# A change to a kernel

A Trainium2 kernel in Tile. Each change is traced through the code before it is run; then its result is given, and at the end why.

## The inputs

From the reference program:

~~~python
D_MODEL = 1024
BATCH = 1
SEQ = 256
DEPTH = 2
GRID_W = 64
BLOCK = 128
EPS = 1e-6
RET_HEADS = 4
RET_DIM = 64
RET_W = RET_HEADS * RET_DIM
LRU_BLOCKS = 4
LRU_BLOCK_DIM = 64
LRU_W = LRU_BLOCKS * LRU_BLOCK_DIM
LRU_CONV = 4
LRU_C = 8.0
ATT_HEADS = 8
ATT_KV_HEADS = 2
ATT_GROUP = ATT_HEADS // ATT_KV_HEADS
ATT_DIM = 64
ATT_W = ATT_HEADS * ATT_DIM
KV_W = ATT_KV_HEADS * ATT_DIM
ROPE_BASE = 10000.0
MIX_W = RET_W + LRU_W + ATT_W
IN_W = 4 * RET_W + 2 * LRU_W + ATT_W + 2 * KV_W
PEER_HEADS = 8
PEER_KEYS = 128
PEER_EXPERTS = PEER_KEYS * PEER_KEYS
PEER_HALF = 128
PEER_QDIM = 2 * PEER_HALF
PEER_TOPK = 16
PEER_CHUNK = 128
kernel_name = "hybrid_ret_lru_gqa_peer_encoder"
_drawn_inputs = setup_inputs
def setup_inputs(seed: int = 0) -> dict:
    key = jax.random.key(seed)
    ks = jax.random.split(key, 24)
    L, D = DEPTH, D_MODEL
    f32 = jnp.float32
    nrm = lambda k, shape, s: jax.random.normal(k, shape, f32) * s
    x = nrm(ks[0], (BATCH, SEQ, D), 1.0)
    ln1_w = 1.0 + nrm(ks[1], (L, D), 0.01)
    w_in = nrm(ks[2], (L, D, IN_W), D ** -0.5)
    base = jnp.log(1.0 - 2.0 ** (-5.0 - jnp.arange(RET_HEADS, dtype=f32)))
    ret_log_decay = base[None, None, :] * (1.0 + nrm(ks[3], (L, 2, RET_HEADS), 0.05))
    ret_gn_w = 1.0 + nrm(ks[4], (L, RET_W), 0.01)
    lru_conv_w = nrm(ks[5], (L, LRU_CONV, LRU_W), LRU_CONV ** -0.5)
    lru_conv_b = nrm(ks[6], (L, LRU_W), 0.01)
    lru_gate_w = nrm(ks[7], (L, 2, 2, LRU_BLOCKS, LRU_BLOCK_DIM, LRU_BLOCK_DIM), LRU_BLOCK_DIM ** -0.5)
    lru_gate_b = nrm(ks[8], (L, 2, 2, LRU_W), 0.01)
    a_c = jax.random.uniform(ks[9], (L, 2, LRU_W), f32, 0.9, 0.999)
    a0 = a_c ** (1.0 / LRU_C)
    lru_lambda = jnp.log(a0) - jnp.log1p(-a0)
    attn_q_norm = 1.0 + nrm(ks[10], (L, ATT_DIM), 0.01)
    attn_k_norm = 1.0 + nrm(ks[11], (L, ATT_DIM), 0.01)
    w_out = nrm(ks[12], (L, MIX_W, D), (2.0 * MIX_W) ** -0.5)
    ln2_w = 1.0 + nrm(ks[13], (L, D), 0.01)
    peer_wq = nrm(ks[14], (L, D, PEER_HEADS * PEER_QDIM), D ** -0.5)
    peer_keys = nrm(ks[15], (L, PEER_HEADS, 2, PEER_KEYS, PEER_HALF), PEER_HALF ** -0.5)
    peer_u = nrm(ks[16], (L, PEER_EXPERTS, D), D ** -0.5)
    peer_v = nrm(ks[17], (L, PEER_EXPERTS, D), D ** -0.5)
    lnf_w = 1.0 + nrm(ks[18], (D,), 0.01)
    return {"x": x, "ln1_w": ln1_w, "w_in": w_in, "ret_log_decay": ret_log_decay,
            "ret_gn_w": ret_gn_w, "lru_conv_w": lru_conv_w, "lru_conv_b": lru_conv_b,
            "lru_gate_w": lru_gate_w, "lru_gate_b": lru_gate_b, "lru_lambda": lru_lambda,
            "attn_q_norm": attn_q_norm, "attn_k_norm": attn_k_norm, "w_out": w_out,
            "ln2_w": ln2_w, "peer_wq": peer_wq, "peer_keys": peer_keys, "peer_u": peer_u,
            "peer_v": peer_v, "lnf_w": lnf_w}
def setup_inputs(seed=0):
    import zlib
    import numpy as np
    out = dict(_drawn_inputs(seed))
    spreads = {}
    factors = {'ln1_w': 7.085,
     'ret_gn_w': 8.0,
     'lru_gate_b': 8.0,
     'attn_q_norm': 8.0,
     'attn_k_norm': 8.0,
     'ln2_w': 8.0,
     'peer_wq': 2.716,
     'peer_keys': 2.721,
     'peer_u': 3.024,
     'peer_v': 2.724,
     'lnf_w': 5.813}
    for name, (base, spread) in spreads.items():
        noise = np.random.default_rng([zlib.crc32(name.encode()), seed]).standard_normal(out[name].shape)
        drawn = base * np.exp(spread * noise) if base else spread * noise
        out[name] = __import__('jax').numpy.asarray(drawn.astype(out[name].dtype))
    for name, factor in factors.items():
        out[name] = (out[name] * factor).astype(out[name].dtype)
    return out
~~~

## The kernel

This version passes the check below.

~~~python
from contextlib import ExitStack
import numpy as np
import concourse.bass as bass
import concourse.tile as tile
from concourse import mybir
from concourse._compat import with_exitstack
F32 = mybir.dt.float32
F32R = mybir.dt.float32r
BF16 = mybir.dt.bfloat16
U32 = mybir.dt.uint32
AF = mybir.ActivationFunctionType
ALU = mybir.AluOpType
AX = mybir.AxisListType
PSUM = bass.MemoryType.PSUM
P = 128
D = 1024
T = 256
NT = 2
DEPTH = 2
EPS = 1e-6
ND = D // P
RH = 4
HD = 64
NK = 128
PH = 8
TOPK = 16
MUL, ADD, SUB, POW, EQ = ALU.mult, ALU.add, ALU.subtract, ALU.pow, ALU.is_equal
BIG = 3.0e38
GC = 0.7978845608028654
GA = 0.044715
SW = 64
CG = 104
NR = 11
TB = 8
VP = (0, 1)
UP = (0, 1)
B_H0, B_H1, B_Y0 = 2.2, 2.4, 2.0
def constants():
    f = np.float32
    ident = np.eye(P, dtype=f)
    t = np.arange(T, dtype=f)
    lin = np.linspace(0.0, 1.0, HD // 2, dtype=f)
    ret_inv = (f(1.0) / np.power(f(10000.0), lin, dtype=f)).astype(f)
    ang = (t[:, None] * ret_inv[None, :]).astype(f)
    ang = np.concatenate([ang, ang], -1)
    rc, rs = np.cos(ang).astype(f), np.sin(ang).astype(f)
    rs[:, :32] *= -1
    n = HD // 4
    ax_inv = np.power(f(10000.0), (-np.arange(n, dtype=f) / f(n)).astype(f), dtype=f)
    rows = (np.arange(T) // 64).astype(f)
    cols = (np.arange(T) % 64).astype(f)
    ar = (rows[:, None] * ax_inv[None]).astype(f)
    ac = (cols[:, None] * ax_inv[None]).astype(f)
    aa = np.concatenate([ar, ar, ac, ac], -1)
    acs, asn = np.cos(aa).astype(f), np.sin(aa).astype(f)
    asn[:, 0:16] *= -1
    asn[:, 32:48] *= -1
    rope = np.stack([rc, rs, acs, asn], 1).reshape(NT, P, 4, HD).transpose(1, 0, 2, 3)
    j = np.arange(T)[:, None]
    i = np.arange(T)[None, :]
    mn = np.stack([np.maximum(i - j, 0), np.maximum(j - i, 0)], 0).astype(f)
    mn = mn.reshape(2, NT, P, T).transpose(2, 0, 1, 3)
    iota = np.broadcast_to(np.arange(P, dtype=f), (P, P))
    return {
        "c_ident": np.ascontiguousarray(ident),
        "c_rope": np.ascontiguousarray(rope),
        "c_mn": np.ascontiguousarray(mn),
        "c_iota": np.ascontiguousarray(iota),
    }
class Side:
    def __init__(self):
        self.q = []
        self.debt = 0.0
    def add(self, gen):
        self.q.append(gen)
    def adv(self, us):
        self.debt += us
        while self.q and self.debt > 0:
            try:
                self.debt -= next(self.q[0])
            except StopIteration:
                self.q.pop(0)
        if not self.q:
            self.debt = 0.0
    def flush(self):
        self.adv(1e9)
@with_exitstack
def trunk(ctx, tc, x, ln1_w, w_in, ret_log_decay, ret_gn_w, lru_conv_w, lru_conv_b, lru_gate_w,
          lru_gate_b, lru_lambda, attn_q_norm, attn_k_norm, w_out, ln2_w, peer_wq, peer_kt,
          peer_ut, peer_v, lnf_w, c_ident, c_rope, c_mn, c_iota, out, layers=DEPTH, do_peer=True):
    nc = tc.nc
    V, A, G, TE = nc.vector, nc.scalar, nc.gpsimd, nc.tensor
    cp = ctx.enter_context(tc.tile_pool(name="cp", bufs=1))
    sp = ctx.enter_context(tc.tile_pool(name="sp", bufs=2))
    ps = ctx.enter_context(tc.tile_pool(name="ps", bufs=2, space=PSUM))
    side = Side()
    def acc_tile():
        return ps.tile([P, 512], F32, tag="acc", bufs=4, name="acc")
    def tr_tile():
        return ps.tile([P, 512], F32, tag="tr", bufs=2, name="tr")
    def hd_tile():
        return ps.tile([P, 512], F32, tag="hd", bufs=2, name="hd")
    def raw_tile():
        return sp.tile([P, D], F32, tag="raw", bufs=5, name="raw")
    def hl_tiles():
        return (sp.tile([P, D], F32R, tag="hi", bufs=3, name="hi"),
                sp.tile([P, D], F32R, tag="lo", bufs=3, name="lo"))
    def split(src, hi, lo, lo_eng=None):
        A.activation(hi, src, AF.Copy)
        (lo_eng or V).tensor_sub(lo, src, hi.bitcast(F32))
    xs = cp.tile([P, NT, D], F32, name="xs")
    nc.sync.dma_start(xs, x.rearrange("b (n p) d -> p (b n) d", p=P))
    ident = cp.tile([P, P], F32, name="ident")
    nc.scalar.dma_start(ident, c_ident)
    rope = cp.tile([P, NT, 4, HD], F32, name="rope")
    nc.scalar.dma_start(rope, c_rope)
    iota = cp.tile([P, P], F32, name="iota")
    nc.scalar.dma_start(iota, c_iota)
    mhalf = cp.tile([P, 32], F32, name="mhalf")
    V.memset(mhalf, -0.5)
    lg = cp.tile([P, DEPTH * 2 * RH], F32, name="lg")
    nc.scalar.dma_start(lg, ret_log_decay.rearrange("l d h -> (l d h)").unsqueeze(0)
                        .to_broadcast([P, DEPTH * 2 * RH]))
    def norm_rows(wrow, tt, dst):
        sq = raw_tile()
        st = sp.tile([P, 2], F32, tag="nst", bufs=4, name="nst")
        A.activation(sq, xs[:, tt], AF.Square, accum_out=st[:, 0:1])
        V.tensor_scalar(st[:, 1:2], st[:, 0:1], 1.0 / D, EPS, op0=MUL, op1=ADD)
        rs = sp.tile([P, 1], F32, tag="nrs", bufs=4, name="nrs")
        G.tensor_tensor(rs, st[:, 1:2], mhalf[:, :1], op=POW)
        V.scalar_tensor_tensor(dst, xs[:, tt], rs, wrow, op0=MUL, op1=MUL)
    def norm_T(w, hiT, loT):
        wb = raw_tile()
        nc.scalar.dma_start(wb, w.unsqueeze(0).to_broadcast([P, D]))
        for tt in range(NT):
            xn = raw_tile()
            norm_rows(wb, tt, xn)
            for hf in range(2):
                pt = tr_tile()
                for k in range(4):
                    c = hf * 4 + k
                    TE.transpose(pt[:, k * P:(k + 1) * P], xn[:, c * P:(c + 1) * P], ident)
                pv = pt.rearrange("p (k t) -> p k t", k=4)
                o = (slice(None), slice(hf * 4, hf * 4 + 4), slice(tt * P, (tt + 1) * P))
                split(pv, hiT[o], loT[o])
    def three(o, lh, ll, rh, rl, first, last, skip=False):
        TE.matmul(o, lh, rh, start=first, stop=False, skip_group_check=skip)
        TE.matmul(o, lh, rl, start=False, stop=False, skip_group_check=skip)
        TE.matmul(o, ll, rh, start=False, stop=last, skip_group_check=skip)
    hT = cp.tile([P, ND, T], F32R, name="hT")
    lT = cp.tile([P, ND, T], F32R, name="lT")
    iotT = cp.tile([P, P, TB], BF16, name="iotT")
    pcol = cp.tile([P, 2, DEPTH * 11], F32, name="pcol")
    hgb = cp.tile([P, 2, DEPTH, 4], F32, name="hgb")
    c2 = cp.tile([P, 2, DEPTH, 2], F32, name="c2")
    def setup():
        V.tensor_copy(iotT, iota.unsqueeze(2).to_broadcast([P, P, TB]))
        prow = cp.tile([P, 2 * P], F32, name="prow")
        V.memset(prow, 0.0)
        for l in range(DEPTH):
            nc.scalar.dma_start(prow[l * NR:l * NR + 4], lru_conv_w[l])
            nc.scalar.dma_start(prow[l * NR + 4:l * NR + 5], lru_conv_b[l:l + 1])
            nc.scalar.dma_start(prow[l * NR + 5:l * NR + 9], lru_gate_b[l].rearrange("a b c -> (a b) c"))
            nc.scalar.dma_start(prow[l * NR + 9:l * NR + 11], lru_lambda[l])
        for ct in range(2):
            pt = tr_tile()
            TE.transpose(pt[:, :P], prow[:, ct * P:(ct + 1) * P], ident)
            V.tensor_copy(pcol[:, ct], pt[:, :DEPTH * NR])
        NL = 2 * DEPTH * 2
        lam = cp.tile([P, 2, DEPTH, 2], F32, name="lam")
        for l in range(DEPTH):
            V.tensor_copy(lam[:, :, l], pcol[:, :, l * NR + 9:l * NR + 11])
            V.tensor_scalar(hgb[:, :, l], pcol[:, :, l * NR + 5:l * NR + 9], 0.5, None, op0=MUL)
        lamf = lam.rearrange("p a b c -> p (a b c)")
        lt = [cp.tile([P, NL], F32, name=f"lt{i}") for i in range(5)]
        V.scalar_tensor_tensor(lt[0], lamf, -1.0, lamf, op0=MUL, op1=ALU.max)
        A.activation(lt[1], lt[0], AF.Exp, scale=-1.0)
        V.tensor_scalar(lt[2], lt[1], 2.0, None, op0=ADD)
        V.reciprocal(lt[2], lt[2])
        V.tensor_mul(lt[1], lt[1], lt[2])
        V.tensor_mul(lt[2], lt[1], lt[1])
        V.memset(lt[3], 1.0 / 15.0)
        for c in (13, 11, 9, 7, 5, 3, 1):
            V.tensor_mul(lt[3], lt[3], lt[2])
            V.tensor_scalar(lt[3], lt[3], 1.0 / c, None, op0=ADD)
        V.scalar_tensor_tensor(lt[3], lt[3], 2.0, lt[1], op0=MUL, op1=MUL)
        V.tensor_scalar(lt[4], lamf, -1.0, 0.0, op0=MUL, op1=ALU.max)
        V.tensor_add(lt[3], lt[3], lt[4])
        V.tensor_scalar(c2.rearrange("p a b c -> p (a b c)"), lt[3], 2.0, None, op0=MUL)
    def mix(l, mp, ms):
        mixH = mp.tile([P, ND, T], F32R, name="mixH")
        mixL = mp.tile([P, ND, T], F32R, name="mixL")
        gwt = mp.tile([P, 2, 4, P], F32, name="gwt")
        G.memset(gwt, 0.0)
        gsrc = lru_gate_w[l].rearrange("d g n k m -> n k (d g) m")
        for n in range(4):
            q = (n % 2) * 64
            nc.scalar.dma_start(gwt[q:q + 64, n // 2, :, q:q + 64], gsrc[n])
        qkw = mp.tile([P, 2, HD], F32, name="qkw")
        nc.scalar.dma_start(qkw[:, 0], attn_q_norm[l:l + 1].to_broadcast([P, HD]))
        nc.scalar.dma_start(qkw[:, 1], attn_k_norm[l:l + 1].to_broadcast([P, HD]))
        gnw = mp.tile([P, 256], F32, name="gnw")
        nc.scalar.dma_start(gnw, ret_gn_w[l:l + 1].to_broadcast([P, 256]))
        mnt = mp.tile([P, 2, NT, T], F32, tag="hh", name="mnt")
        nc.scalar.dma_start(mnt, c_mn)
        norm_T(ln1_w[l], hT, lT)
        if l == 0:
            setup()
        acw = mp.tile([P, NT, 2, HD], F32, name="acw")
        asw = mp.tile([P, NT, 2, HD], F32, name="asw")
        qk4 = qkw.rearrange("p q (r s e) -> p q r s e", r=2, s=2)
        for tt in range(NT):
            G.tensor_mul(acw[:, tt], qkw, rope[:, tt, 2].unsqueeze(1).to_broadcast([P, 2, HD]))
            as4 = asw[:, tt].rearrange("p q (r s e) -> p q r s e", r=2, s=2)
            rs4 = rope[:, tt, 3].rearrange("p (r s e) -> p r s e", r=2, s=2)
            for s in range(2):
                G.tensor_mul(as4[:, :, :, s], qk4[:, :, :, 1 - s],
                             rs4[:, :, s].unsqueeze(1).to_broadcast([P, 2, 2, 16]))
        V.tensor_scalar(gnw, gnw, 0.5, None, op0=MUL)
        dec = mp.tile([P, RH, NT, T], F32, name="dec")
        for h in range(RH):
            tmp = ms.tile([P, NT, T], F32, tag="aro", name="dtmp")
            fw = lg[:, (l * 2) * RH + h:(l * 2) * RH + h + 1]
            bw = lg[:, (l * 2 + 1) * RH + h:(l * 2 + 1) * RH + h + 1]
            V.tensor_scalar(tmp, mnt[:, 1], bw, None, op0=MUL)
            V.scalar_tensor_tensor(tmp, mnt[:, 0], fw, tmp, op0=MUL, op1=ADD)
            A.activation(dec[:, h], tmp, AF.Exp)
        xpad = mp.tile([P, 2, T + 4], F32, name="xpad")
        gb = mp.tile([P, 2, T], F32, name="gb")
        V.memset(xpad, 0.0)
        pl = [acc_tile() for _ in range(2)]
        for d2 in range(ND // 2):
            raw = raw_tile()
            nc.sync.dma_start(raw.rearrange("p (k c) -> p k c", k=2),
                              w_in[l, d2 * 2 * P:(d2 + 1) * 2 * P, 1024:1536].rearrange("(k p) c -> p k c", p=P))
            hi, lo = hl_tiles()
            split(raw, hi, lo, G if d2 % 2 else V)
            for k in range(2):
                d = d2 * 2 + k
                for c in range(4):
                    s = slice(k * 512 + c * P, k * 512 + (c + 1) * P)
                    three(pl[c // 2][:, (c % 2) * T:(c % 2 + 1) * T], hi[:, s], lo[:, s], hT[:, d], lT[:, d],
                          d == 0 and c % 2 == 0, d == ND - 1, skip=True)
        A.activation(xpad[:, :, 2:2 + T], pl[0].rearrange("p (c t) -> p c t", c=2), AF.Copy)
        V.tensor_copy(gb, pl[1].rearrange("p (c t) -> p c t", c=2))
        def lru():
            xc = mp.tile([P, 2, T], F32, tag="xc", name="xc")
            for ct in range(2):
                w = lambda j: pcol[:, ct, l * NR + j:l * NR + j + 1]
                V.tensor_scalar(xc[:, ct], xpad[:, ct, 0:T], w(0), w(4), op0=MUL, op1=ADD)
                for j in range(1, 4):
                    V.scalar_tensor_tensor(xc[:, ct], xpad[:, ct, j:j + T], w(j), xc[:, ct], op0=MUL, op1=ADD)
                yield 1.6
            th = mp.tile([P, 2, 2, 2, T], F32, name="th")
            for ct in range(2):
                for dr in range(2):
                    pg = hd_tile()
                    for g in range(2):
                        TE.matmul(pg[:, g * T:(g + 1) * T], gwt[:, ct, dr * 2 + g], xc[:, ct],
                                  start=g == 0, stop=True, skip_group_check=True)
                    for g in range(2):
                        A.activation(th[:, g, dr, ct], pg[:, g * T:(g + 1) * T], AF.Tanh, scale=0.5,
                                     bias=hgb[:, ct, l, dr * 2 + g:dr * 2 + g + 1])
                    yield 0.5
            tm = mp.tile([P, 2, 2, T], F32, tag="tm", name="tm")
            for ct in range(2):
                for dr in range(2):
                    A.activation(tm[:, dr, ct], th[:, 0, dr, ct], AF.Tanh, scale=c2[:, ct, l, dr:dr + 1],
                                 bias=c2[:, ct, l, dr:dr + 1])
            yield 0.5
            rr = mp.tile([P, 2, 2, T], F32, tag="rr", name="rr")
            V.tensor_scalar(rr, tm, 1.0, None, op0=ADD)
            V.reciprocal(rr, rr)
            yield 1.5
            sq = mp.tile([P, 2, 2, T], F32, tag="lsq", name="lsq")
            A.activation(sq, tm, AF.Sqrt)
            aa = tm
            for dr in range(2):
                V.scalar_tensor_tensor(th[:, 1, dr], th[:, 1, dr], 1.0, xc, op0=ADD, op1=MUL)
            yield 1.2
            V.tensor_mul(th[:, 1], th[:, 1], rr)
            V.tensor_scalar(aa, rr, 2.0, -1.0, op0=MUL, op1=ADD)
            yield 1.8
            V.tensor_mul(th[:, 1], th[:, 1], sq)
            yield 1.2
            hh = mp.tile([P, 2, 2, T], F32, tag="hh", name="hh")
            for ct in range(2):
                V.tensor_tensor_scan(hh[:, 0, ct], aa[:, 0, ct], th[:, 1, 0, ct], 0.0, op0=MUL, op1=ADD)
                V.tensor_tensor_scan(hh[:, 1, ct][:, ::-1], aa[:, 1, ct][:, ::-1], th[:, 1, 1, ct][:, ::-1], 0.0,
                                     op0=MUL, op1=ADD)
                yield 0.8
            u = mp.tile([P, 2, T], F32, tag="gu", name="gu")
            A.activation(u, gb, AF.Square)
            V.tensor_scalar(u, u, GC * GA, GC, op0=MUL, op1=ADD)
            G.tensor_mul(u, u, gb)
            A.activation(u, u, AF.Tanh)
            V.scalar_tensor_tensor(u, u, 1.0, gb, op0=ADD, op1=MUL)
            yield 1.0
            V.tensor_add(hh[:, 0], hh[:, 0], hh[:, 1])
            V.scalar_tensor_tensor(u, u, 0.5, hh[:, 0], op0=MUL, op1=MUL)
            split(u, mixH[:, 2:4], mixL[:, 2:4])
            yield 1.8
        side.add(lru())
        pa = [[acc_tile() for _ in range(2)] for _ in range(NT)]
        for d in range(ND):
            raw = raw_tile()
            nc.sync.dma_start(raw[:, :768], w_in[l, d * P:(d + 1) * P, 1536:2304])
            hi, lo = hl_tiles()
            split(raw[:, :768], hi[:, :768], lo[:, :768], G)
            for tt in range(NT):
                t = slice(tt * P, (tt + 1) * P)
                three(pa[tt][0], hT[:, d, t], lT[:, d, t], hi[:, :512], lo[:, :512], d == 0, d == ND - 1)
                three(pa[tt][1][:, :256], hT[:, d, t], lT[:, d, t], hi[:, 512:768], lo[:, 512:768],
                      d == 0, d == ND - 1)
            side.adv(1.5)
        qk = mp.tile([P, NT, 10, HD], F32, name="qk")
        vt = mp.tile([P, NT, P], F32, name="vt")
        for tt in range(NT):
            A.activation(qk[:, tt, 0:8], pa[tt][0].rearrange("p (h e) -> p h e", e=HD), AF.Copy)
            A.activation(qk[:, tt, 8:10], pa[tt][1][:, 0:128].rearrange("p (h e) -> p h e", e=HD), AF.Copy)
            V.tensor_copy(vt[:, tt], pa[tt][1][:, 128:256])
        qT = mp.tile([P, 4, T], F32, name="qT")
        kT = mp.tile([P, 2, T], F32, name="kT")
        srq = mp.tile([P, NT, 10], F32, name="srq")
        pr = mp.tile([P, NT, 8, T], F32, name="pr")
        def att():
            for tt in range(NT):
                sqt = ms.tile([P, 10, HD], F32, tag="art", name="asq")
                A.activation(sqt, qk[:, tt], AF.Square)
                ss = ms.tile([P, 10], F32, tag="ass", name="ass")
                V.tensor_reduce(ss, sqt, axis=AX.X, op=ADD)
                V.tensor_scalar(ss, ss, 1.0 / HD, EPS, op0=MUL, op1=ADD)
                G.tensor_tensor(srq[:, tt], ss, mhalf[:, :10], op=POW)
                ro = ms.tile([P, 10, HD], F32, tag="aro", name="aro")
                rt = ms.tile([P, 10, HD], F32, tag="art", name="art")
                for a, b, w in ((0, 8, 0), (8, 10, 1)):
                    V.tensor_mul(ro[:, a:b], qk[:, tt, a:b],
                                 acw[:, tt, w].unsqueeze(1).to_broadcast([P, b - a, HD]))
                    x5 = qk[:, tt, a:b].rearrange("p h (r s e) -> p h r s e", r=2, s=2)
                    r5 = rt[:, a:b].rearrange("p h (r s e) -> p h r s e", r=2, s=2)
                    s5 = asw[:, tt, w].rearrange("p (r s e) -> p r s e", r=2, s=2)
                    for s in range(2):
                        V.tensor_mul(r5[:, :, :, s], x5[:, :, :, 1 - s],
                                     s5[:, :, s].unsqueeze(1).to_broadcast([P, b - a, 2, 16]))
                yield 2.5
                V.tensor_add(ro, ro, rt)
                k2 = ms.tile([P, 2, 2, HD], F32, tag="k2", name="k2")
                for o in range(2):
                    V.tensor_mul(k2[:, :, o], ro[:, 8:10], srq[:, tt, 8:10].unsqueeze(2).to_broadcast([P, 2, HD]))
                V.tensor_scalar(srq[:, tt], srq[:, tt], HD ** -0.5, None, op0=MUL)
                t = slice(tt * P, (tt + 1) * P)
                pt = tr_tile()
                for c in range(4):
                    TE.transpose(pt[:, c * P:(c + 1) * P], ro[:, 2 * c:2 * c + 2].rearrange("p h e -> p (h e)"), ident)
                V.tensor_copy(qT[:, :, t], pt.rearrange("p (c t) -> p c t", c=4))
                pt = tr_tile()
                for c in range(2):
                    TE.transpose(pt[:, c * P:(c + 1) * P], k2[:, c].rearrange("p o e -> p (o e)"), ident)
                V.tensor_copy(kT[:, :, t], pt[:, :2 * P].rearrange("p (c t) -> p c t", c=2))
                yield 2.5
            sm = mp.tile([P, NT, 8, 4], F32, name="sm")
            for tt in range(NT):
                for c2_ in range(2):
                    pe = [hd_tile(), hd_tile()]
                    for cc in range(2):
                        for o in range(2):
                            q = o * 64
                            TE.matmul(pe[o][:, cc * T:(cc + 1) * T],
                                      qT[q:q + 64, 2 * c2_ + cc, tt * P:(tt + 1) * P], kT[q:q + 64, c2_, :],
                                      start=cc == 0, stop=True, skip_group_check=True)
                    for o in range(2):
                        hs = slice(4 * c2_ + o, 4 * c2_ + o + 3, 2)
                        V.tensor_reduce(sm[:, tt, hs, 0:1], pe[o].rearrange("p (o t) -> p o t", o=2), axis=AX.X,
                                        op=ALU.max)
                        V.scalar_tensor_tensor(sm[:, tt, hs, 1], sm[:, tt, hs, 0], -1.0, srq[:, tt, hs],
                                               op0=MUL, op1=MUL)
                        for cc in range(2):
                            h = 4 * c2_ + 2 * cc + o
                            A.activation(pr[:, tt, h], pe[o][:, cc * T:(cc + 1) * T], AF.Exp,
                                         scale=srq[:, tt, h:h + 1], bias=sm[:, tt, h, 1:2],
                                         accum_out=sm[:, tt, h, 2:3])
                        V.reciprocal(sm[:, tt, hs, 3], sm[:, tt, hs, 2])
                        for cc in range(2):
                            h = 4 * c2_ + 2 * cc + o
                            V.tensor_scalar(pr[:, tt, h], pr[:, tt, h], sm[:, tt, h, 3:4], None, op0=MUL)
                        yield 1.5
            for c in range(4):
                pT = ms.tile([P, 2, NT, T], F32, tag="pT", name="pT")
                for o in range(2):
                    pt = tr_tile()
                    for jt in range(NT):
                        for it in range(NT):
                            TE.transpose(pt[:, (jt * 2 + it) * P:(jt * 2 + it + 1) * P],
                                         pr[:, it, 2 * c + o, jt * P:(jt + 1) * P], ident)
                    (A.copy if o else V.tensor_copy)(pT[:, o], pt.rearrange("p (j t) -> p j t", j=2))
                po = hd_tile()
                g = (c // 2) * HD
                for jt in range(NT):
                    for o in range(2):
                        TE.matmul(po[o * HD:(o + 1) * HD, :T], vt[:, jt, g:g + HD], pT[:, o, jt],
                                  start=jt == 0, stop=jt == 1)
                split(po[:, :T], mixH[:, 4 + c], mixL[:, 4 + c])
                yield 1.2
        side.add(att())
        pr4 = [[acc_tile() for _ in range(2)] for _ in range(NT)]
        for d in range(ND):
            raw = raw_tile()
            nc.sync.dma_start(raw, w_in[l, d * P:(d + 1) * P, 0:1024])
            hi, lo = hl_tiles()
            split(raw, hi, lo, G)
            for tt in range(NT):
                t = slice(tt * P, (tt + 1) * P)
                for hf in range(2):
                    o = slice(hf * 512, (hf + 1) * 512)
                    three(pr4[tt][hf], hT[:, d, t], lT[:, d, t], hi[:, o], lo[:, o], d == 0, d == ND - 1)
            side.adv(1.5)
        rqk = mp.tile([P, NT, 8, HD], F32, tag="rr", name="rqk")
        rv = mp.tile([P, NT, 256], F32, tag="lsq", name="rv")
        rg = mp.tile([P, NT, 256], F32, tag="gu", name="rg")
        for tt in range(NT):
            A.activation(rqk[:, tt], pr4[tt][0].rearrange("p (h e) -> p h e", e=HD), AF.Copy)
            V.tensor_copy(rg[:, tt], pr4[tt][1][:, 256:512])
            A.activation(rv[:, tt], pr4[tt][1][:, 0:256], AF.Copy)
        def ret():
            rT = mp.tile([P, 4, T], F32, tag="tm", name="rT")
            gg = mp.tile([P, NT, 256], F32, tag="xc", name="gg")
            for tt in range(NT):
                ro = ms.tile([P, 8, HD], F32, tag="aro", name="rro")
                rt = ms.tile([P, 8, HD], F32, tag="art", name="rrt")
                V.tensor_mul(ro, rqk[:, tt], rope[:, tt, 0].unsqueeze(1).to_broadcast([P, 8, HD]))
                for s in range(2):
                    a, b = slice(s * 32, s * 32 + 32), slice((1 - s) * 32, (1 - s) * 32 + 32)
                    V.tensor_mul(rt[:, :, a], rqk[:, tt, :, b],
                                 rope[:, tt, 1, a].unsqueeze(1).to_broadcast([P, 8, 32]))
                V.tensor_add(ro, ro, rt)
                pt = tr_tile()
                for c in range(4):
                    TE.transpose(pt[:, c * P:(c + 1) * P], ro[:, 2 * c:2 * c + 2].rearrange("p h e -> p (h e)"), ident)
                A.activation(rT[:, :, tt * P:(tt + 1) * P], pt.rearrange("p (c t) -> p c t", c=4), AF.Copy)
                A.activation(gg[:, tt], rg[:, tt], AF.Tanh, scale=0.5)
                yield 2.5
            for tt in range(NT):
                V.scalar_tensor_tensor(gg[:, tt], gg[:, tt], 1.0, rg[:, tt], op0=ADD, op1=MUL)
                V.tensor_mul(gg[:, tt], gg[:, tt], gnw)
            yield 1.2
            sd = dec
            for h in range(RH):
                q = (h % 2) * 64
                pp = hd_tile()
                for jt in range(NT):
                    TE.matmul(pp[:, jt * T:(jt + 1) * T], rT[q:q + 64, 2 + h // 2, jt * P:(jt + 1) * P],
                              rT[q:q + 64, h // 2, :], start=jt == 0, stop=True, skip_group_check=True)
                V.scalar_tensor_tensor(sd[:, h], pp.rearrange("p (j t) -> p j t", j=2), HD ** -0.5, dec[:, h],
                                       op0=MUL, op1=MUL)
                yield 0.7
            oT = ms.tile([P, 2, T], F32, tag="k2", name="oT")
            for c in range(2):
                po = hd_tile()
                for jt in range(NT):
                    for o in range(2):
                        h = (2 * c + o) * HD
                        TE.matmul(po[o * HD:(o + 1) * HD, :T], rv[:, jt, h:h + HD], sd[:, 2 * c + o, jt],
                                  start=jt == 0, stop=jt == 1)
                A.activation(oT[:, c], po[:, :T], AF.Copy)
                yield 0.3
            for it in range(NT):
                po = tr_tile()
                for c in range(2):
                    TE.transpose(po[:, c * P:(c + 1) * P], oT[:, c, it * P:(it + 1) * P], ident)
                sqt = ms.tile([P, RH, HD], F32, tag="rsq", name="rsq")
                ov = po[:, :256].rearrange("p (h e) -> p h e", e=HD)
                A.activation(sqt, ov, AF.Square)
                ss = ms.tile([P, 2, RH], F32, tag="rss", name="rss")
                V.tensor_reduce(ss[:, 0], sqt, axis=AX.X, op=ADD)
                V.tensor_scalar(ss[:, 0], ss[:, 0], 1.0 / HD, EPS, op0=MUL, op1=ADD)
                G.tensor_tensor(ss[:, 1], ss[:, 0], mhalf[:, :RH], op=POW)
                V.tensor_mul(sqt, ov, ss[:, 1].unsqueeze(2).to_broadcast([P, RH, HD]))
                V.tensor_mul(sqt, sqt, gg[:, it].rearrange("p (h e) -> p h e", e=HD))
                pt = hd_tile()
                for c in range(2):
                    TE.transpose(pt[:, c * P:(c + 1) * P], sqt[:, 2 * c:2 * c + 2].rearrange("p h e -> p (h e)"), ident)
                pv = pt[:, :2 * P].rearrange("p (c t) -> p c t", c=2)
                t = slice(it * P, (it + 1) * P)
                split(pv, mixH[:, 0:2, t], mixL[:, 0:2, t])
                yield 1.5
        side.add(ret())
        side.flush()
        pw = [[acc_tile() for _ in range(2)] for _ in range(NT)]
        order = (2, 3, 4, 5, 6, 7, 0, 1)
        for n, c in enumerate(order):
            raw = raw_tile()
            nc.sync.dma_start(raw, w_out[l, c * P:(c + 1) * P])
            hi, lo = hl_tiles()
            split(raw, hi, lo, G if n % 2 else V)
            for tt in range(NT):
                t = slice(tt * P, (tt + 1) * P)
                for hf in range(2):
                    o = slice(hf * 512, (hf + 1) * 512)
                    three(pw[tt][hf], mixH[:, c, t], mixL[:, c, t], hi[:, o], lo[:, o], n == 0, n == ND - 1)
        for tt in range(NT):
            for hf in range(2):
                o = slice(hf * 512, (hf + 1) * 512)
                V.tensor_add(xs[:, tt, o], xs[:, tt, o], pw[tt][hf])
    def peer(l, pp):
        Gt = pp.tile([P, CG, T], F32, name="Gt")
        Gf = Gt.rearrange("p a t -> p (a t)")
        ga = pp.tile([P, 3, NT, PH, TOPK], F32, name="ga")
        fvs = pp.tile([P, NT, PH, TOPK], F32, name="fvs")
        gT = pp.tile([P, 5, T], BF16, name="gT")
        end = [CG * T]
        def early(n):
            end[0] -= n
            assert end[0] >= SW * T
            return Gf[:, end[0]:end[0] + n]
        scs = early(16 * NK * 2).rearrange("p (n k e) -> p n k e", n=NT, k=16)
        tmp = []
        for _ in range(2):
            tmp.append(dict(sv=early(64), si=early(64).bitcast(U32), sif=early(64), cand=early(512),
                            fi=early(32).bitcast(U32), ij=early(64).bitcast(U32), ijf=early(64), eq=early(512)))
        qs = early(1024).rearrange("p (k t) -> p k t", k=4)
        keyT = early(2048).rearrange("p (k n) -> p k n", k=16)
        norm_T(ln2_w[l], hT, lT)
        nc.scalar.dma_start(keyT.rearrange("p k n -> p (k n)"), peer_kt[l])
        tog = [0]
        def topk(tt, b):
            t_ = tmp[tog[0] % 2]
            tog[0] += 1
            sv = t_["sv"].rearrange("p (k e) -> p k e", k=4)
            si = t_["si"].rearrange("p (k e) -> p k e", k=4)
            sif = t_["sif"].rearrange("p (k e) -> p k e", k=4)
            for k in range(4):
                s = scs[:, tt, b * 4 + k]
                V.max(out=sv[:, k, 0:8], in_=s)
                V.max_index(out=si[:, k, 0:8], in_max=sv[:, k, 0:8], in_values=s)
                V.match_replace(out=s, in_to_replace=sv[:, k, 0:8], in_values=s, imm_value=-BIG)
                V.max(out=sv[:, k, 8:16], in_=s)
                V.max_index(out=si[:, k, 8:16], in_max=sv[:, k, 8:16], in_values=s)
                yield 1.0
            V.tensor_copy(sif, si)
            cand = t_["cand"].rearrange("p (h a b) -> p h a b", h=2, a=TOPK)
            hs = slice(b * 2, b * 2 + 2)
            for h in range(2):
                V.tensor_tensor(cand[:, h], sv[:, 2 * h].unsqueeze(2).to_broadcast([P, TOPK, TOPK]),
                                sv[:, 2 * h + 1].unsqueeze(1).to_broadcast([P, TOPK, TOPK]), op=ADD)
            fi = t_["fi"].rearrange("p (h k) -> p h k", h=2)
            for h in range(2):
                cf = cand[:, h].rearrange("p a b -> p (a b)")
                fv = fvs[:, tt, b * 2 + h]
                V.max(out=fv[:, 0:8], in_=cf)
                V.max_index(out=fi[:, h, 0:8], in_max=fv[:, 0:8], in_values=cf)
                V.match_replace(out=cf, in_to_replace=fv[:, 0:8], in_values=cf, imm_value=-BIG)
                V.max(out=fv[:, 8:16], in_=cf)
                V.max_index(out=fi[:, h, 8:16], in_max=fv[:, 8:16], in_values=cf)
                yield 2.0
            ij = t_["ij"].rearrange("p (z h k) -> p z h k", z=2, h=2)
            ijf = t_["ijf"].rearrange("p (z h k) -> p z h k", z=2, h=2)
            V.tensor_scalar(ij[:, 0], fi, 4, None, op0=ALU.logical_shift_right)
            V.tensor_scalar(ij[:, 1], fi, 15, None, op0=ALU.bitwise_and)
            V.tensor_copy(ijf, ij)
            eq = t_["eq"].rearrange("p (h k i) -> p h k i", h=2, k=TOPK)
            for z in range(2):
                V.tensor_tensor(eq, ijf[:, z].unsqueeze(3).to_broadcast([P, 2, TOPK, TOPK]),
                                iota[:, :TOPK].unsqueeze(1).unsqueeze(1).to_broadcast([P, 2, TOPK, TOPK]), op=EQ)
                for h in range(2):
                    V.tensor_mul(eq[:, h], eq[:, h],
                                 sif[:, 2 * h + z].unsqueeze(1).to_broadcast([P, TOPK, TOPK]))
                V.tensor_reduce(ga[:, z, tt, hs], eq, axis=AX.X, op=ADD)
                yield 2.0
        def gates(tt):
            ge = pp.tile([P, PH, TOPK], F32, tag="ge", bufs=1, name="ge")
            gs = pp.tile([P, PH], F32, tag="gs", bufs=1, name="gs")
            V.tensor_sub(ge, fvs[:, tt], fvs[:, tt, :, 0:1].to_broadcast([P, PH, TOPK]))
            A.activation(ge, ge, AF.Exp)
            V.tensor_reduce(gs, ge, axis=AX.X, op=ADD)
            V.reciprocal(gs, gs)
            V.tensor_mul(ga[:, 2, tt], ge, gs.unsqueeze(2).to_broadcast([P, PH, TOPK]))
            yield 0.9
        def turn():
            for z in range(3):
                pt = hd_tile()
                for tt in range(NT):
                    TE.transpose(pt[:, tt * P:(tt + 1) * P], ga[:, z, tt].rearrange("p h k -> p (h k)"), ident)
                V.tensor_copy(gT[:, z], pt[:, :T])
                if z == 2:
                    r = pp.tile([P, T], F32, tag="gr", bufs=1, name="gr")
                    V.tensor_sub(r, pt[:, :T], gT[:, 2])
                    V.tensor_copy(gT[:, 3], r)
                    V.tensor_sub(r, r, gT[:, 3])
                    V.tensor_copy(gT[:, 4], r)
                yield 0.5
        sa = Side()
        for b in range(4):
            pq = [acc_tile() for _ in range(2)]
            for d2 in range(4):
                raw = raw_tile()
                nc.sync.dma_start(raw.rearrange("p (k c) -> p k c", k=2),
                                  peer_wq[l, d2 * 2 * P:(d2 + 1) * 2 * P, b * 512:(b + 1) * 512]
                                  .rearrange("(k p) c -> p k c", p=P))
                hi, lo = hl_tiles()
                split(raw, hi, lo, G)
                for k in range(2):
                    d = d2 * 2 + k
                    for c in range(4):
                        s = slice(k * 512 + c * P, k * 512 + (c + 1) * P)
                        o = pq[c // 2][:, (c % 2) * T:(c % 2 + 1) * T]
                        first, last = d == 0 and c % 2 == 0, d == ND - 1
                        three(o, hi[:, s], lo[:, s], hT[:, d], lT[:, d], first, last, skip=True)
                sa.adv(2.4)
            for c in range(2):
                A.activation(qs[:, 2 * c:2 * c + 2], pq[c].rearrange("p (k t) -> p k t", k=2), AF.Copy)
            for tt in (1, 0):
                pt = hd_tile()
                for k in range(4):
                    TE.matmul(pt[:, k * NK:(k + 1) * NK], qs[:, k, tt * P:(tt + 1) * P], keyT[:, b * 4 + k],
                              start=k == 0, stop=True, skip_group_check=True)
                A.activation(scs[:, tt, b * 4:b * 4 + 4], pt.rearrange("p (k n) -> p k n", k=4), AF.Copy)
            sa.add(topk(1, b))
        def wbuild(a0):
            segs = []
            a = a0
            while a < a0 + SW:
                n = min(a0 + SW - a, CG - a % CG)
                segs.append((a - a0, n, a % CG))
                a += n
            for t0 in range(0, T, TB):
                t = slice(t0, t0 + TB)
                ob = pp.tile([P, P, TB], BF16, tag="ob", bufs=2, name="ob")
                oe = pp.tile([P, SW, TB], BF16, tag="oe", bufs=2, name="oe")
                oa = []
                V.tensor_tensor(ob, iotT, gT[:, 1, t].unsqueeze(1).to_broadcast([P, P, TB]), op=EQ)
                V.tensor_tensor(oe, iotT[:, a0:a0 + SW],
                                gT[:, 0, t].unsqueeze(1).to_broadcast([P, SW, TB]), op=EQ)
                for z in range(3):
                    o = pp.tile([P, SW, TB], BF16, tag="oa", bufs=6, name="oa")
                    oa.append(o)
                    V.tensor_mul(o, oe, gT[:, 2 + z, t].unsqueeze(1).to_broadcast([P, SW, TB]))
                pt = tr_tile()
                for k in range(TB):
                    for z in range(3):
                        TE.matmul(pt[:, k * SW:(k + 1) * SW], ob[:, :, k], oa[z][:, :, k],
                                  start=k == 0 and z == 0, stop=z == 2, skip_group_check=True)
                yield 1.95
                pv = pt.rearrange("p (k a) -> p a k", a=SW)
                for o, n, slot in segs:
                    g = Gt[:, slot:slot + n, t]
                    V.tensor_mul(g, g, pv[:, o:o + n])
                yield 0.65
        py = [[acc_tile() for _ in range(2)] for _ in range(NT)]
        uT = {}
        def u_prep(a):
            raw = raw_tile()
            nc.sync.dma_start(raw, peer_ut[l, a])
            hi, lo = hl_tiles()
            split(raw, hi, lo, G if a < SW or UP[a % len(UP)] else V)
            uT[a] = hi, lo
        def hid(a):
            hi, lo = uT.pop(a)
            ph = hd_tile()
            for d in range(ND):
                o = slice(d * P, (d + 1) * P)
                three(ph[:, :T], hi[:, o], lo[:, o], hT[:, d], lT[:, d], d == 0, d == ND - 1)
            A.activation(Gt[:, a % CG], ph[:, :T], AF.Gelu_apprx_tanh)
        vs = {}
        def v_prep(a):
            raw = raw_tile()
            nc.sync.dma_start(raw, peer_v[l, a * P:(a + 1) * P])
            hi, lo = hl_tiles()
            split(raw, hi, lo, G if VP[a % len(VP)] else V)
            vs[a] = hi, lo
        pq4 = {}
        def p_split(a):
            ph = pp.tile([P, T], F32R, tag="ph", bufs=3, name="ph")
            pl = pp.tile([P, T], F32R, tag="pl", bufs=3, name="pl")
            split(Gt[:, a % CG], ph, pl)
            pq4[a] = ph, pl
        def ymm(a):
            vh, vl = vs.pop(a)
            ph, pl = pq4.pop(a)
            for tt in range(NT):
                t = slice(tt * P, (tt + 1) * P)
                for hf in range(2):
                    o = slice(hf * 512, (hf + 1) * 512)
                    three(py[tt][hf], ph[:, t], pl[:, t], vh[:, o], vl[:, o], a == 0, a == NK - 1)
        for b in range(4):
            sa.add(topk(0, b))
        sa.add(gates(1))
        sa.add(gates(0))
        sa.add(turn())
        def hid_step(a):
            if a + 1 < NK:
                u_prep(a + 1)
            hid(a)
        def y_step(a):
            if a + 1 < NK:
                v_prep(a + 1)
            if (a + 2) % SW > 1 and a + 2 < NK:
                p_split(a + 2)
            ymm(a)
        def y_first(a):
            p_split(a)
            p_split(a + 1)
        u_prep(0)
        for a in range(SW):
            hid_step(a)
            sa.adv(B_H0)
        sa.flush()
        sa.add(wbuild(0))
        for a in range(SW, CG):
            hid_step(a)
            sa.adv(B_H1)
        sa.flush()
        v_prep(0)
        y_first(0)
        for a in range(SW):
            y_step(a)
            if CG + a < NK:
                hid_step(CG + a)
                if CG + a == NK - 1:
                    sa.add(wbuild(SW))
            else:
                sa.adv(B_Y0)
        sa.flush()
        y_first(SW)
        for a in range(SW, NK):
            y_step(a)
        for tt in range(NT):
            for hf in range(2):
                o = slice(hf * 512, (hf + 1) * 512)
                V.tensor_add(xs[:, tt, o], xs[:, tt, o], py[tt][hf])
    for l in range(layers):
        with tc.tile_pool(name=f"mp{l}", bufs=1) as mp, tc.tile_pool(name=f"ms{l}", bufs=2) as ms:
            mix(l, mp, ms)
        if do_peer:
            with tc.tile_pool(name=f"pp{l}", bufs=1) as pp:
                peer(l, pp)
    wb = raw_tile()
    nc.scalar.dma_start(wb, lnf_w.unsqueeze(0).to_broadcast([P, D]))
    for tt in range(NT):
        o = raw_tile()
        norm_rows(wb, tt, o)
        nc.sync.dma_start(out[0, tt * P:(tt + 1) * P], o)
_INS = ["x", "ln1_w", "w_in", "ret_log_decay", "ret_gn_w", "lru_conv_w", "lru_conv_b", "lru_gate_w",
        "lru_gate_b", "lru_lambda", "attn_q_norm", "attn_k_norm", "w_out", "ln2_w", "peer_wq", "peer_kt",
        "peer_ut", "peer_v", "lnf_w"]
def lay(inputs):
    a = {n: np.asarray(v) for n, v in inputs.items()}
    a["peer_kt"] = a["peer_keys"].transpose(0, 4, 1, 2, 3).reshape(DEPTH, P, 2 * PH * NK)
    a["peer_ut"] = a["peer_u"].reshape(DEPTH, NK, NK, ND, P).transpose(0, 1, 4, 3, 2).reshape(DEPTH, NK, P, D)
    every = {n: np.ascontiguousarray(a[n]) for n in _INS}
    every.update(constants())
    return every
def kernel(**inputs):
    import concourse.bacc as _bacc
    from concourse.bass_utils import run_bass_kernel_spmd as _run
    nc = _bacc.Bacc("TRN2", target_bir_lowering=False, num_devices=1)
    arrays, args = {}, []
    for name, a in lay(inputs).items():
        arrays[f"in_{name}_dram"] = a
        args.append(nc.dram_tensor(f"in_{name}_dram", a.shape, mybir.dt.from_np(a.dtype), kind="ExternalInput").ap())
    args.append(nc.dram_tensor("out_0_dram", (1, T, D), F32, kind="ExternalOutput").ap())
    with tile.TileContext(nc) as tc:
        trunk(tc, *args)
    r = _run(nc, [arrays], core_ids=[0])
    return r.results[0]["out_0_dram"]
~~~

## The check

Each version is built for the chip and then run in the instruction-level simulator with its race detector on. The run must end, and the outputs must be finite and agree with the reference within bounds. A version can fail by a data race, a semaphore race, a deadlock, NaN or inf, wrong values, a read of memory that it has not written, or a refusal by the build. The simulator fills memory that was never written with NaN and refuses most reads of bytes that still belong to an earlier tile. Tile gives a tile its slot at its first write; tiles of one tag take their slots in the order in which the code first writes them, while other ready work may be reordered; a deadlock over slots is found when the kernel is built.

## Change 1, to the kernel above

~~~diff
--- before.py
+++ after.py
@@ -35,6 +35,7 @@
 VP = (0, 1)
 UP = (0, 1)
 B_H0, B_H1, B_Y0 = 2.2, 2.4, 2.0
+LAG = 8.0
 def constants():
     f = np.float32
     ident = np.eye(P, dtype=f)
@@ -512,13 +513,14 @@
             end[0] -= n
             assert end[0] >= SW * T
             return Gf[:, end[0]:end[0] + n]
-        scs = early(16 * NK * 2).rearrange("p (n k e) -> p n k e", n=NT, k=16)
         tmp = []
         for _ in range(2):
             tmp.append(dict(sv=early(64), si=early(64).bitcast(U32), sif=early(64), cand=early(512),
                             fi=early(32).bitcast(U32), ij=early(64).bitcast(U32), ijf=early(64), eq=early(512)))
+        scs = early(16 * NK * 2).rearrange("p (n k e) -> p n k e", n=NT, k=16)
         qs = early(1024).rearrange("p (k t) -> p k t", k=4)
         keyT = early(2048).rearrange("p (k n) -> p k n", k=16)
+        free = end[0] // T
         norm_T(ln2_w[l], hT, lT)
         nc.scalar.dma_start(keyT.rearrange("p k n -> p (k n)"), peer_kt[l])
         tog = [0]
@@ -575,7 +577,9 @@
             V.reciprocal(gs, gs)
             V.tensor_mul(ga[:, 2, tt], ge, gs.unsqueeze(2).to_broadcast([P, PH, TOPK]))
             yield 0.9
+        turned = [False]
         def turn():
+            turned[0] = True
             for z in range(3):
                 pt = hd_tile()
                 for tt in range(NT):
@@ -634,12 +638,12 @@
                     o = pp.tile([P, SW, TB], BF16, tag="oa", bufs=6, name="oa")
                     oa.append(o)
                     V.tensor_mul(o, oe, gT[:, 2 + z, t].unsqueeze(1).to_broadcast([P, SW, TB]))
+                yield 1.95
                 pt = tr_tile()
                 for k in range(TB):
                     for z in range(3):
                         TE.matmul(pt[:, k * SW:(k + 1) * SW], ob[:, :, k], oa[z][:, :, k],
                                   start=k == 0 and z == 0, stop=z == 2, skip_group_check=True)
-                yield 1.95
                 pv = pt.rearrange("p (k a) -> p a k", a=SW)
                 for o, n, slot in segs:
                     g = Gt[:, slot:slot + n, t]
@@ -685,7 +689,9 @@
             sa.add(topk(0, b))
         sa.add(gates(1))
         sa.add(gates(0))
+        sa.add(iter((LAG,)))
         sa.add(turn())
+        sa.add(wbuild(0))
         def hid_step(a):
             if a + 1 < NK:
                 u_prep(a + 1)
@@ -700,14 +706,11 @@
             p_split(a)
             p_split(a + 1)
         u_prep(0)
-        for a in range(SW):
+        for a in range(CG):
+            while a == free and not turned[0]:
+                sa.adv(1.0)
             hid_step(a)
-            sa.adv(B_H0)
-        sa.flush()
-        sa.add(wbuild(0))
-        for a in range(SW, CG):
-            hid_step(a)
-            sa.adv(B_H1)
+            sa.adv(B_H0 if not turned[0] else B_H1)
         sa.flush()
         v_prep(0)
         y_first(0)
~~~

### Trace

**Step 1. The diff, hunk by hunk.**
- `LAG = 8.0`: a new Python constant.
- `scs` moves below `tmp`: offsets inside `Gt` change (tile `Gt`, [P, 104, 256] F32). `free = end[0] // T` is a slot number.
- `turned = [False]`, set by the first `next` of `turn()`.
- In `wbuild`, `yield 1.95` moves ahead of `pt = tr_tile()` and the matmuls. Tags touched: `ob`, `oe`, `oa`, `tr`.
- `sa.add(iter((LAG,)))`, `turn()` and `wbuild(0)` are now queued together before the first `hid_step`.
- The two `hid` loops become one over `range(CG)`, with a `while a == free` drain. The `sa.flush()` after `a = 63` is gone.

**Step 2. Offsets in `Gt`.**
`Gf` holds 104*256 = 26624 floats. One `tmp` dict takes 64+64+64+512+32+64+64+512 = 1376, and two take 2752, so `end` is 23872. `scs` takes 4096, giving 19776. `qs` takes 1024, giving 18752. `keyT` takes 2048, giving 16704. The assertion needs at least 16384 and holds. `free` = 16704 // 256 = 65. Slot 64 covers 16384..16639 and slot 65 covers 16640..16895, so slot 65 is the first to touch `keyT`. The scratch lies wholly at or above 16704, and nothing in it touches slots 0..64.

**Step 3. Can `hid(65)` and later overwrite live scratch?**
`keyT` and `qs` are last read by the scoring matmuls of the `b` loop, all written before any `hid`. `scs` and `tmp` are read only by the `topk` generators. `Side.adv` runs only `self.q[0]` and pops it on `StopIteration`, so once `turn()` has begun, every `topk` and both `gates` have been emitted in full. `while a == free and not turned[0]` holds back `hid_step(65)` until then. The accesses are views of one tile, so Tile orders the later write after the earlier reads. This place holds.

**Step 4. Does the `while` loop end?**
`iter((LAG,))` is a tuple iterator. `next` gives 8.0 once, then `StopIteration`, both of which `adv` handles. Debt falls by 8 and each `adv(1.0)` restores 1, so `turn()` is reached after a few trips. There is no endless loop at trace time.

**Step 5. The moved yield in `wbuild`.**
The first part emits `ob`, `oe` and three `oa`; the second part allocates `pt`, multiplies and updates `Gt`. `ob` and `oe` have bufs=2 and `oa` has bufs=6. Only one `wbuild` runs at a time, because `adv` works on the head of the queue, so at most one group is waiting for its second part. The `tr` tile is now obtained and consumed across only the 0.65 part. No other `tr_tile()` user runs in that phase. No slot cycle is visible.
PSUM flags: the first matmul of `pt` carries `start=k == 0 and z == 0`, clearing the bank's bits. Later columns find clear bits and overwrite, as the Trainium skill's PSUM page describes for disjoint columns. This is unchanged.

**Step 6. What does `wbuild(0)` need when it runs?**
`segs` for `a0 = 0`: n = min(64, 104) = 64, giving the single segment (0, 64, 0). Each `t0` therefore executes `g = Gt[:, 0:64, t]` and `V.tensor_mul(g, g, pv[:, 0:64])`. That reads all of slots 0..63 and needs `hid(0)` to `hid(63)` written earlier. Previously `sa.add(wbuild(0))` came after the loop over `range(SW)`. Now it sits in the queue from the start, and neither its body nor the loop tests `a` against `SW`. The question is when the queue reaches it.

**Step 7. Work ahead of `wbuild(0)`.**
One `topk` yields 4*1.0 + 2*2.0 + 2*2.0 = 12. Eight give 96. Two `gates` give 1.8. LAG gives 8. The sum before `turn()` is 105.8, and `turn()` adds 1.5, so `wbuild(0)` begins once the cumulative advance passes 107.3.

**Step 8. Advance supplied.**
In `b = 0` the queue is empty and debt resets to 0. In `b = 1, 2, 3` there are 4*2.4 = 9.6 each, or 28.8. While the advances of `b = 3` run, the work added is 36, so the queue never empties and no debt is discarded. Afterwards each `hid_step(a)` adds 2.2 until turned.
- a = 0: 31.0. `topk(1, 2)` is still running.
- a = 34: 28.8 + 77.0 = 105.8, the exact edge; float rounding may place the start of `turn()` here or one trip later.
- a = 35: 108.0, if not yet turned. `turn()` runs all three of its parts (debt 2.2 to 0.7). Then `wbuild(0)` emits `ob`, `oe`, `oa`, and debt becomes -1.25.
- a = 36: `hid(36)` is emitted, then `adv(B_H1)` adds 2.4, and debt is 1.15. The second part runs: matmuls, then `V.tensor_mul` on `Gt[:, 0:64, 0:8]`.

If rounding starts `turn()` at a = 34, `adv(2.4)` at a = 35 finishes it and starts the build, and the update again comes around a = 36. The `free` guard never acts, since the turn is long past at a = 65.

**Step 9. Who has written slots 37..63 at that moment?**
`hid(a)` writes `Gt[:, a % CG]`, and only a = 0..36 have been emitted. By Step 2 the scratch starts at 16704, in slot 65. `peer` contains no memset of `Gt`. So `Gt[:, 37:64, 0:8]` has no writer before this read in layer 0. Tile preserves program order between overlapping accesses, so the later `hid(37)` is made to wait for this multiply rather than come before it. The bytes were never written under `Gt`; they are NaN fill or bytes left by a tile of the released mixer pools.

**Step 10. What follows if the read were tolerated?**
`hid(37)` and onward would overwrite those slots with plain gelu, and the columns gated earlier would never be gated again. By a = 63 about 27 further advances of 2.4 (64.8) have passed, roughly 25 of the 32 `t0` groups. Values would be wrong as well, but this comes after the read.

**Step 11. Remaining places.**
`gT` is fully written by `turn()` before `wbuild(0)`. `wbuild(SW)` is still added at `CG + a == NK - 1`, with slots 64..103 and 0..23 written. The added operands are legal: VectorE takes one PSUM input, `pv`. `sa.flush()` before `v_prep(0)` remains.

**Step 12. Weighing.**
The scratch reorder and the guard at slot 65 close. The removed gate at `SW` does not: `wbuild(0)` is expected to read 27 unwritten slots of `Gt` around a = 36, on every schedule, since the program order itself is wrong. The forecast is a refused read of unwritten or stale memory, ahead of any wrong output.

Verdict before the run: it reads memory that it has not written, or goes out of bounds (chance of passing: 3 in 100).

### Result

The version read memory that it had not written, or went out of bounds.

~~~text
RuntimeError: Attempt to read data for sbuf tensor Gt_1200 (id: 175) accessed memory that's potentially conflicting with
  - xpad_227 (line 229, id: 47)
  - gb_228 (line 230, id: 48)
  - th_421 (line 255, id: 71)
  - lsq_486 (line 276, id: 80)
  - qk_550 (line 317, 
~~~

## Trying a fix

Step 9 found this fault: the refused read of Gt_1200 (id 175) is the build's first multiply, reaching slots 37..63 before their hid writes. The stale owners xpad_227, gb_228, th_421, lsq_486 and qk_550 are tiles of the released mixer pool. The message is cut after qk_550.

~~~diff
--- before.py
+++ after.py
@@ -692,5 +692,4 @@
         sa.add(iter((LAG,)))
         sa.add(turn())
-        sa.add(wbuild(0))
         def hid_step(a):
             if a + 1 < NK:
@@ -708,4 +707,6 @@
         u_prep(0)
         for a in range(CG):
+            if a == SW:
+                sa.add(wbuild(0))
             while a == free and not turned[0]:
                 sa.adv(1.0)
~~~

At a = 64 all of slots 0..63 have been written in program order, and the build joins the queue behind any rest of turn(). The guard at slot 65 still protects the scratch from 16704 up, and the flush before v_prep(0) finishes all 32 groups. No tile or slot is added. The remaining risk is a slot or ordering fault from the moved yield or the longer early phase, hidden by the first read; it looks small. Chance of passing: 92 in 100.

The patched version passed the check.

The run confirms that the patch cures the fault: `hid(0)` to `hid(63)` are emitted before `wbuild(0)` joins the queue, and no second fault showed. The patched version was not run on a chip. It gives up queueing the build together with `turn()`, so the queue stands empty from the end of `turn()` until a = 64. A hold inside `wbuild` on the count of emitted hid steps is another place. The guard at slot 65 never acts in either version, because `turn()` begins by a = 35; in the patched version, too, the scratch is safe by that order, and the run does not test the guard.

## Why change 1 failed

The deciding rule comes from the check: the simulator refuses most reads of bytes that still belong to an earlier tile, and it refused this one. Before the change, `sa.add(wbuild(0))` stood after the loop over `range(SW)`, so all 64 slots had their writer first.

A chip would be harmed too (not run): by the code's order, `hid(37)` to `hid(63)` overwrite slots already multiplied, so their gates are lost for the early token groups.

The trace in hindsight. The forecast was right; steps 6 to 9 hold and decided it. Recounted: 2752 + 4096 + 1024 + 2048 floats leave 16704, hence `free` = 65; 28.8 + 35*2.2 = 105.8; 64.8 / 2.6 is about 25 groups. The result settles the doubt in step 9 between NaN fill and leftovers: the bytes named belonged to mixer tiles. The lost gating of step 10 is absent from the patched version as well, because it follows from the same order. From a = 64 to 103 the queue receives 40*2.4 = 96 against 32*2.6 = 83.2 for the build, and `sa.flush()` still stands behind it. The later `hid(104)` to `hid(127)` reuse slots 0 to 23 only after that flush and after the slots have been split. Steps 2 to 4 on the scratch and the `while` loop blame nothing.

To carry over. When a build step is moved earlier in a time-budgeted queue, add up the work ahead of it against the advances supplied, and check that every slot its widest access reads has been written by the trip at which it is emitted.
